# A change to a kernel

A Trainium2 kernel in raw Bass. Each change is traced through the code before it is run; then its result is given, and at the end why.

## The inputs

From the reference program:

~~~python
D_MODEL = 1024
BATCH = 1
SEQ = 512
DEPTH = 1
CHUNK = 64
N_META = 16
Q_BLOCK = 128
EPS = 1e-6
ROPE_THETA = 10000.0
CONV_W = 256
CONV_K = 3
MLA_HEADS = 8
QK_NOPE = 64
QK_ROPE = 32
QK_HEAD = QK_NOPE + QK_ROPE
V_HEAD = 64
MLA_W = MLA_HEADS * V_HEAD
Q_RANK = 256
KV_RANK = 128
RET_HEADS = 4
RET_HEAD = 64
RET_W = RET_HEADS * RET_HEAD
D_MIX = CONV_W + MLA_W + RET_W
IN_SPLITS = (CONV_W, CONV_W, CONV_W, CONV_W, Q_RANK, KV_RANK, QK_ROPE, MLA_W, RET_W, RET_W, RET_W, RET_W)
D_IN = int(np.sum(IN_SPLITS))
IN_OFFSETS = tuple(int(o) for o in np.cumsum(IN_SPLITS)[:-1])
MEM_LEN = 256
GLA_HEADS = 4
GLA_DK = D_MODEL // 8
GLA_DV = D_MODEL // 4
GLA_GATE_RANK = 16
GLA_GATE_TEMP = 16.0
GLA_CHUNK = 64
DSA_HEADS = 8
DSA_KV_HEADS = 2
DSA_HEAD_DIM = 128
IDX_HEADS = 8
IDX_DIM = 64
IDX_TOPK_MAX = 256
MEM_HEADS = 4
MEM_HEAD_DIM = D_MODEL // 4
N_GROUPS = 4
EXPERTS_PER_GROUP = 4
N_EXPERTS = N_GROUPS * EXPERTS_PER_GROUP
EXPERT_TOPK = 2
D_EXPERT = D_MODEL // 4
def setup_inputs(seed=0):
    out = dict(first_inputs(seed))
    for name, value in second_inputs(seed + 1).items():
        if name != "x":
            out[name + "_2"] = value
    return out
def setup_inputs(seed=0):
    import zlib
    import numpy as np
    out = dict(_drawn_inputs(seed))
    spreads = {}
    factors = {'conv_b': 3.946,
     'q_a_norm': 5.877,
     'kv_a_norm': 3.555,
     'q_norm': 8.0,
     'k_norm': 4.273,
     'g_mem_2': 6.32,
     'gla_norm_2': 31.957,
     'dsa_q_norm_2': 28.918,
     'dsa_k_norm_2': 26.239,
     'idx_k_norm_2': 14.692,
     'mem_q_norm_2': 8.0,
     'mem_k_norm_2': 7.805,
     'b_r1_2': 61.921,
     'b_r2_2': 56.877,
     'b_gla_a2_2': 3.387,
     'g_ffn_2': 8.0}
    for name, (base, spread) in spreads.items():
        noise = np.random.default_rng([zlib.crc32(name.encode()), seed]).standard_normal(out[name].shape)
        drawn = base * np.exp(spread * noise) if base else spread * noise
        out[name] = jnp.asarray(drawn.astype(out[name].dtype))
    for name, factor in factors.items():
        out[name] = (out[name] * factor).astype(out[name].dtype)
    return out
~~~

## The kernel

This version passes the check below. Parts that the changes do not touch are left out, as marked.

~~~python
from contextlib import ExitStack
import numpy as np
import concourse.bass as bass
from concourse import mybir
F32 = mybir.dt.float32
F32R = mybir.dt.float32r
ALU = mybir.AluOpType
ACTF = mybir.ActivationFunctionType
X = mybir.AxisListType.X
P = 128
D = 1024
KC = D // P
SEQ = 512
NT = SEQ // P
N_META = 16
L = SEQ + N_META
EPS = 1e-6
CHUNK = 64
QKN, QKR, VH = 64, 32, 64
QKH = QKN + QKR
MLA_H = 8
RET_H, RET_D = 4, 64
# ... lines 23 to 28 left out
N_EXP = 16
# ... lines 30 to 51 left out
        self.at = {}
        self.known = known.setdefault(engine, {})
        self.ends = known.setdefault(engine + " ends", {})
    def done(self, *keys):
        self.count[self.section] += 1
        for key in keys:
            assert key not in self.at, key
            self.at[key] = (self.section, self.count[self.section])
        return self.sems[self.section], 1
    def after(self, *key):
        section, value = self.known.get(key, (self.section, 1)) if not self.ends else self.known[key]
        return self.sems[section], value
def weight_items(w):
    items = {}
    def add(name, src, cols, chunks=KC, per=2):
        n = sum(b - a for a, b in cols)
        units = []
        for k0 in range(0, chunks, per):
            pieces, at = [], 0
# ... lines 71 to 187 left out
    for i, step in enumerate(these):
# ... lines 189 to 193 left out
def make_order():
# ... lines 195 to 235 left out
    first = item("w_out20")
    order += first[:8] + [("router_weights",)] + first[8:]
    tiles = [[("part", "w_out21", u, b) for u in range(KC // 2)] for b in range(NT)]
    order += tiles[0] + tiles[1] + [("ffn_tile", 0)] + tiles[2] + [("router", 0), ("ffn_tile", 1)]
# ... lines 240 to 251 left out
NORMS = {"h": "ln_w", "h2": "g_mix_2", "mem": "g_mem_2"}
def program(nc, w, out, known):
# ... lines 254 to 256 left out
    for step in order:
# ... lines 258 to 263 left out
    expert_unit = len(units)
    for e in range(N_EXP):
        units += items[f"expert{e}"] + items[f"down{e}0"] + items[f"down{e}1"]
    with ExitStack() as ctx:
# ... lines 268 to 271 left out
        def semaphore(name):
            return ctx.enter_context(nc.semaphore(name))
        ps = ctx.enter_context(nc.psum_tensor("ps", [P, 8, 512], F32))
        psf = ps[:, :, :].rearrange("p b n -> p (b n)")
# ... lines 276 to 283 left out
        x1 = sb("x1", [P, NT, D], 113)
# ... lines 285 to 290 left out
        ss = sb("ss", [P, 8, 72], 131.75)
        sm = sb("sm", [P, 4, 32], 134)
# ... lines 293 to 330 left out
        kT = sb("kT", [P, 2, L], 89)
# ... lines 332 to 393 left out
        xs_hi = sb("xs_hi", [P, NT, D], SC, F32R)
        xs_lo = sb("xs_lo", [P, NT, D], SC + 16, F32R)
# ... lines 396 to 403 left out
        combine = sb("combine", [P, NT, N_EXP + 1], SC + 57.3125)
# ... lines 405 to 437 left out
        for g, (_, _, pieces) in enumerate(units):
# ... lines 439 to 458 left out
        DVE = Progress(nc, ctx, "vector", sections, known)
        POOL = Progress(nc, ctx, "gpsimd", sections, known)
        def col(gain, n=0):
            return gains[:, GAINS[gain] + n:GAINS[gain] + n + 1]
        NORM_TILES = {"h": [(x1[:, t, :], xs[:, t, :], P) for t in range(NT)] + [(meta[:, :], metas[:, :], N_META)],
                      "h2": [(x1[:, t, :], xs[:, t, :], P) for t in range(NT)],
# ... lines 465 to 467 left out
        def turn_of(j):
            m, i = divmod(j, 2)
            return m // NT, m % NT, 2 * (m // NT) + i, i
# ... lines 471 to 478 left out
        HEAD_TILES = [(kind, t) for t in range(NT + 1) for kind in ("q", "k") if (kind, t) != ("q", NT)]
        HEAD_STATS = {("dsa", "q0"): (0, 16), ("dsa", "q1"): (16, 32), ("dsa", "k"): (32, 40),
                      ("mem", "k"): (40, 48), ("mem", "q0"): (48, 56), ("mem", "q1"): (56, 64)}
        def q_scale(tag, j):
            h, t = divmod(j, NT)
# ... lines 484 to 489 stand in the diff
            for name, row in list(GAINS.items())[part::2]:
                src = w[name][0]
                if name in ("ret_norm", "idx_k_norm_2"):
                    for half in range(2):
# ... lines 494 to 504 left out
        def split_slot(g):
            if g < expert_unit:
                n = (g - (g > router_unit)) % SPLIT_SLOTS
                return w_hi[:, n, :], w_lo[:, n, :]
            i = (g - expert_unit) % E_SLOTS
# ... lines 510 to 516 left out
        def low_by(g):
            return DVE if g == router_unit or g >= expert_unit and (g - expert_unit) % E_UNITS >= 4 else POOL
        def slot_free(g):
            if g < expert_unit:
                before = g - (g > router_unit) - SPLIT_SLOTS
                return ("unit", before + (before >= router_unit)) if before >= 0 else None
            i = g - expert_unit
            if i >= E_SLOTS:
                return "unit", g - E_SLOTS
            return ("unit", expert_unit - 1) if i < 4 else ("routed", NT - 1) if i < 8 else ("resorted", KC - 1)
# ... lines 527 to 607 left out
        def _(sp):
            for t in range(NT):
                sp.dma_start(x1[:, t, :], w["x"][0, P * t:P * (t + 1), :]).then_inc(x_in, 16)
            sp.dma_start(meta[:, :], w["meta_tokens"]).then_inc(x_in, 16)
            sp.dma_start(ident[:, :], w["c_ident"]).then_inc(const_in, 16)
            sp.dma_start(gla_mask[:, :], w["c_gla_mask"]).then_inc(const_in, 16)
            sp.dma_start(dsa_mask[:, :], w["c_dsa_mask"]).then_inc(const_in, 16)
            sp.dma_start(rope[:, :], w["c_rope"]).then_inc(rope_in, 16)
            sp.dma_start(qk_gain[:, 0, :], w["q_norm"][0].partition_broadcast(P)).then_inc(rope_in, 16)
            sp.dma_start(qk_gain[:, 1, :], w["k_norm"][0].partition_broadcast(P)).then_inc(rope_in, 16)
            for g, (chunks, n, pieces) in enumerate(units):
                if raw_before[g] is not None:
                    sp.wait_ge(*low_by(raw_before[g]).after("w_lo", raw_before[g]))
                if g == expert_unit + RAW_SLOTS:
                    for t in range(NT):
                        sp.wait_ge(*DVE.after("x", "w_out21", t))
# ... lines 624 to 630 stand in the diff
                        sp.wait_ge(*DVE.after("x", "w_out1", t))
                        sp.dma_start(out[0, P * t:P * (t + 1), :], x1[:, t, :]).then_inc(x_away, 16)
                if g == first_unit["w_out20"]:
                    sp.wait_ge(x_away, 16 * NT)
                    sp.wait_ge(*PE.after("m_O", NT * MEM_H - 1))
                    for t in range(NT):
                        sp.dma_start(x1[:, t, :], out[0, P * t:P * (t + 1), :]).then_inc(x_home, 16)
                slot = raw_slot(g)[:, 0:len(chunks) * n].rearrange("p (k n) -> p k n", n=n)
                for a, b, src in pieces:
                    sp.dma_start(slot[:, :, a:b], src).then_inc(w_landed[raw_at(g)], 16)
            for i in range(RAW_SLOTS):
                sp.wait_ge(*low_by(raw_last[RAW_SLOTS + i]).after("w_lo", raw_last[RAW_SLOTS + i]))
            for t in range(NT):
                sp.dma_start(x1[:, t, :], out[0, P * t:P * (t + 1), :]).then_inc(x_back, 16)
            for t in range(NT):
                sp.wait_ge(*DVE.after("x", LAST, t))
                sp.dma_start(out[0, P * t:P * (t + 1), :], x1[:, t, :]).then_inc(stored, 16)
            sp.wait_ge(stored, 16 * NT)
        @block.gpsimd
        def _(pool):
# ... lines 651 to 653 left out
            load_gains(pool, 0)
            fill = [0]
            def split_low(upto):
                for g in range(fill[0], upto):
                    chunks, n, _ = units[g]
# ... lines 659 to 664 stand in the diff
                                       ALU.subtract).then_inc(*POOL.done(("w_lo", g)))
                fill[0] = max(fill[0], upto)
            def mla_norm_keys(t):
                rows = P if t < NT else N_META
                at = 32 + 8 * t
                x3 = k_sb[0:rows, t, :].rearrange("p (h n) -> p h n", h=MLA_H)
                pool.wait_ge(*DVE.after("r", "head"))
                pool.tensor_tensor(x3, x3, ss[0:rows, 4, at:at + 8].unsqueeze(2).to_broadcast([rows, MLA_H, QKH]),
                                   ALU.mult).then_inc(*POOL.done(("hn1", "k", t)))
                pool.wait_ge(*POOL.after("hn1", "k", t))
                pool.tensor_tensor(x3, x3, qk_gain[0:rows, 1, :].unsqueeze(1).to_broadcast([rows, MLA_H, QKH]),
                                   ALU.mult).then_inc(*POOL.done(("hn2", "k", t)))
            for step, *a in order:
                if step == "mla_norm":
                    mla_norm_keys(a[0])
                elif step == "section":
                    POOL.section = a[0]
                    if a[0] == "experts":
                        pool.memset(all_ones[:, :], 1.0).then_inc(*POOL.done(("all_ones",)))
                elif step == "small":
                    split_low(min(expert_unit, first_unit[a[0]] + 3))
                elif step == "part" and a[2] == 0:
# ... lines 687 to 693 stand in the diff
                                       ALU.subtract).then_inc(*POOL.done(("xs_lo", t)))
        n_gain_dmas = len(GAINS) // 2 + 1
        @block.tensor
        def _(pe):
            readers = {b: [] for b in range(8)}
# ... lines 699 to 706 left out
            def small_item(name):
                (chunks, n, _), = items[name]
# ... lines 709 to 712 left out
                pe.wait_ge(*POOL.after("w_lo", g))
# ... lines 714 to 731 left out
            def operand(name):
                if name.startswith("w_uq"):
                    return cq_hi, cq_lo, 0
                if name.startswith("w_ukv"):
                    return ckv_hi[:, :].unsqueeze(1), ckv_lo[:, :].unsqueeze(1), N_META
# ... lines 737 to 741 left out
            def part(name, u, b):
                g = first_unit[name] + u
                chunks, n, _ = items[name][u]
# ... lines 745 to 747 left out
                if b == 0:
# ... lines 749 to 751 left out
                    pe.wait_ge(*POOL.after("w_lo", g))
# ... lines 753 to 763 left out
                if b == "meta":
                    for i in range(META_BLOCKS[name]):
                        for j, k in enumerate(chunks):
                            at = P * (i + (2 if name == "latent" else 0))
# ... lines 768 to 771 left out
                else:
                    for j, k in enumerate(chunks):
                        first = u == 0 and j == 0
                        last = u == last_u and j == len(chunks) - 1
                        if name in BY_FEATURE:
                            cols = slice(P * b, P * b + P)
                            mm = product(ps[:, b, :], wh[:, j, cols], wl[:, j, cols],
                                         a_hi[:, k, off:off + SEQ], a_lo[:, k, off:off + SEQ], first, last)
                        else:
                            rows = slice(off + P * b, off + P * b + P) if b < NT else slice(0, P)
                            mm = product(ps[:, b, 0:n], a_hi[:, k, rows], a_lo[:, k, rows], wh[:, j, :], wl[:, j, :],
                                         first, last)
# ... lines 784 to 786 left out
            def norm(name):
                tiles = NORM_TILES[name]
                full = [t for t in tiles if t[2] == P]
                for k in range(KC):
                    bank = 4 + k % 4
                    claim(bank, (DVE, ("lo", name, k)))
                    for i, (_, scaled, _) in enumerate(full):
# ... lines 794 to 803 left out
            def attention_transposes(tag, h, width, q_bank, k_bank, q_src, k_src):
# ... lines 805 to 808 left out
                claim(k_bank, (DVE, ("kT", tag, h)))
                claim(k_bank + 1, (DVE, ("kT", tag, h)))
# ... lines 811 to 813 left out
                tr.then_inc(*PE.done(("kT", tag, h)))
            def mla_scores(j):
                _, t, h, i = turn_of(j)
                n = P * (t + 1)
                if t == 0:
                    pe.wait_ge(*ACT.after("qT", "mla", h))
                    pe.wait_ge(*DVE.after("kT", "mla", h))
                at = score_at(t)
                if at < 5 * SEQ:
# ... lines 823 to 831 stand in the diff
                pe.wait_ge(*DVE.after("prob", "mla", j))
                claim(4, (DVE, ("PTm", "mla", j)))
                pe.transpose(ps[0:N_META, 4, 256:256 + P], prob[:, j % 3, 0:N_META], ident[:, :]).then_inc(*PE.done(("PTm", "mla", j)))
                claim(6, (ACT, ("PT", "mla", j)))
                for b in range(t + 1):
# ... lines 837 to 853 left out
            def mla_transposes(h):
# ... lines 855 to 857 left out
                attention_transposes("mla", h, QKH, 6, 4, lambda t: q_sb[:, t, QKH * h:QKH * (h + 1)],
                                     lambda t: k_sb[:, t, QKH * h:QKH * (h + 1)])
# ... lines 860 to 865 left out
            def ret_scores(h):
                pe.wait_ge(*ACT.after("qT", "ret", h))
                pe.wait_ge(*DVE.after("kT", "ret", h))
# ... lines 869 to 1045 left out
            def ffn_tile(t):
                pe.wait_ge(*DVE.after("x", "w_out21", t))
                for k in range(KC):
# ... lines 1049 to 1051 left out
                    tr = pe.transpose(ps[:, bank, P * (k % 4):P * (k % 4) + P], x1[:, t, P * k:P * k + P], ident[:, :])
# ... lines 1053 to 1066 left out
            def sort():
                pe.wait_ge(*DVE.after("hot"))
                pe.wait_ge(*POOL.after("all_ones"))
# ... lines 1070 to 1074 left out
            def combine_sorted():
                pe.wait_ge(*DVE.after("combine"))
                claim(6, (DVE, ("combine_s",)))
                for s in range(NT):
                    for t in range(NT):
                        mm = pe.matmul(ps[:, 6, (N_EXP + 1) * s:(N_EXP + 1) * (s + 1)], perm[:, t, P * s:P * s + P].bitcast(F32),
                                       combine[:, t, :], start=(t == 0), stop=(t == NT - 1), skip_group_check=True)
# ... lines 1082 to 1088 stand in the diff
                    for t in range(NT):
                        for i, x in enumerate((xs_hi, xs_lo)):
                            mm = pe.matmul(ps[:, k, :], x[:, t, P * k:P * k + P], perm[:, t, :], start=(t + i == 0),
                                           stop=(t == NT - 1 and i == 1))
                    mm.then_inc(*PE.done(("resorted", k)))
# ... lines 1094 to 1097 left out
            def down(v):
                e, s = divmod(v, NT)
                g0 = expert_unit + E_UNITS * e + 4
# ... lines 1101 to 1120 left out
            def visit(v):
                e, s = divmod(v, NT)
                g0 = expert_unit + E_UNITS * e
# ... lines 1124 to 1246 left out
                elif step == "ffn_tile":
# ... lines 1248 to 1267 left out
        def _(act):
            fill = [0]
            def split_high(upto):
                for g in range(fill[0], upto):
                    if g == router_unit:
                        continue
                    chunks, n, _ = units[g]
# ... lines 1275 to 1280 left out
            def rsqrt_start(key, v):
# ... lines 1282 to 1284 left out
                nc.scalar.activation(v[1], v[1], ACTF.Exp, scale=-0.5).then_inc(*ACT.done(("y0", *key)))
# ... lines 1286 to 1299 left out
            def norm(name):
# ... lines 1301 to 1305 left out
                for k in range(KC):
                    act.wait_ge(*PE.after("T", name, k))
                    nc.scalar.activation(hi[:, k, off:off + n], ps[:, 4 + k % 4, 0:n], ACTF.Copy,
                                         scale=col(NORMS[name], k)).then_inc(*ACT.done(("hi", name, k)))
# ... lines 1310 to 1327 left out
            def evict(name, b):
# ... lines 1329 to 1342 left out
                elif name == "latent":
                    act.wait_ge(*PE.after("acc", name, b))
                    if b == "meta":
                        nc.scalar.activation(ckv_hi[:, 0:N_META], ps[:, 4, 0:N_META], ACTF.Copy,
                                             scale=col("kv_a_norm")).then_inc(*ACT.done(("ckv_hi", "meta")))
                        nc.scalar.activation(ckv_sq[:, 0:N_META], ps[:, 4, 0:N_META],
                                             ACTF.Square).then_inc(*ACT.done(("latent_sq", "meta")))
                    elif b == 2:
                        nc.scalar.activation(ckv_sq[:, N_META:], ps[:, 2, :], ACTF.Square).then_inc(*ACT.done(("latent_sq", 2)))
                        nc.scalar.activation(ckv_hi[:, N_META:], ps[:, 2, :], ACTF.Copy,
                                             scale=col("kv_a_norm")).then_inc(*ACT.done(("ckv_hi",)))
                    else:
                        nc.scalar.activation(cq_sq[:, b, :], ps[:, b, :], ACTF.Square).then_inc(*ACT.done(("latent_sq", b)))
                        nc.scalar.activation(cq_hi[:, b, :], ps[:, b, :], ACTF.Copy,
                                             scale=col("q_a_norm", b)).then_inc(*ACT.done(("cq_hi", b)))
                elif name.startswith("w_uq"):
# ... lines 1359 to 1361 left out
                    nc.scalar.activation(q_sb[:, b, 384 * n:384 * n + 384], ps[:, b, 0:384], ACTF.Copy,
                                         scale=ss[:, 2, b:b + 1]).then_inc(*ACT.done(("q_raw", n, b)))
                elif name.startswith("w_ukv"):
# ... lines 1365 to 1367 left out
                    nc.scalar.activation(dst[:, :, 0:QKN], src[:, :, 0:QKN], ACTF.Copy,
                                         scale=ss[0:rows, 2, NT + b:NT + b + 1]).then_inc(*ACT.done(("k_raw", n, b)))
# ... lines 1370 to 1425 left out
            def resort():
                for k in range(KC):
                    act.wait_ge(*PE.after("resorted", k))
                    nc.scalar.activation(mix_hi[:, k, :], ps[:, k, :], ACTF.Copy,
                                         scale=col("g_ffn_2", k)).then_inc(*ACT.done(("s_hi", k)))
# ... lines 1431 to 1440 left out
            def visit(v):
# ... lines 1442 to 1449 left out
                nc.scalar.activation(e_silu[:, :], ps[:, v % NT, 0:D_EXP], ACTF.Silu,
                                     scale=combine_s[:, v % NT, N_EXP:N_EXP + 1]).then_inc(*ACT.done(("e_silu", v)))
# ... lines 1452 to 1461 left out
            def gla_decays(h):
# ... lines 1463 to 1466 left out
                nc.scalar.activation(gz[:, :], ps[:, 7, :], ACTF.Identity, bias=col("b_gla_a2_2", h)).then_inc(*ACT.done(("g_z", h)))
# ... lines 1468 to 1472 left out
                nc.scalar.activation(gex[:, :], gab[:, :], ACTF.Exp, scale=-1.0).then_inc(*ACT.done(("g_ex", h)))
                act.wait_ge(*ACT.after("g_ex", h))
                nc.scalar.activation(gex[:, :], gex[:, :], ACTF.Ln, bias=1.0).then_inc(*ACT.done(("g_ln", h)))
# ... lines 1476 to 1479 left out
                nc.scalar.activation(g_ke[:, s, :], glc[:, :], ACTF.Exp, scale=k).then_inc(*ACT.done(("g_e3", h)))
                nc.scalar.activation(g_qd[:, s, :], gab[:, :], ACTF.Exp, scale=k).then_inc(*ACT.done(("g_e1", h)))
                nc.scalar.activation(g_ki[:, s, :], gab[:, :], ACTF.Exp, scale=-k).then_inc(*ACT.done(("g_e2", h)))
                nc.scalar.activation(g_dec[:, s, :], gab[:, CHUNK - 1::CHUNK], ACTF.Exp, scale=k).then_inc(*ACT.done(("g_dec", h)))
# ... lines 1484 to 1486 left out
            def gla_values(h):
                for t in range(NT):
# ... lines 1489 to 1493 left out
                    at = gla_stat(h, t)
                    nc.scalar.activation(gsq[:, :], src, ACTF.Square,
                                         accum_out=ss[:, 5, at:at + 1]).then_inc(*ACT.done(("g_oss", h, t)))
            def mix(tag):
                for c in range(KC):
                    act.wait_ge(*PE.after("mixT", tag, c))
                    nc.scalar.activation(mix_hi[:, c, :], ps[:, 4 + c % 4, :], ACTF.Copy,
                                         scale=col("gla_norm_2", c % 2) if tag == "gla" else 1.0
                                         ).then_inc(*ACT.done(("mix_hi", tag, c)))
            def idx_key():
# ... lines 1504 to 1511 left out
                nc.scalar.activation(ikT[:, :], ps[:, 6, :], ACTF.Copy, scale=col("idx_k_norm_2")).then_inc(*ACT.done(("ikT",)))
# ... lines 1513 to 1519 left out
            def head_transposed(tag, c, dst, n, gain):
                act.wait_ge(*PE.after(tag, c))
                nc.scalar.activation(dst, ps[:, 4 + c % 4, 0:n], ACTF.Copy, scale=gain).then_inc(*ACT.done((tag, c)))
# ... lines 1523 to 1533 left out
            def dsa_scores(j):
                n = P * (j % NT + 1)
                act.wait_ge(*DVE.after("d_nmax", j))
                nc.scalar.activation(d_prob[:, j % 3, 0:n], d_prob[:, j % 3, 0:n], ACTF.Exp, bias=sm[:, 1, j:j + 1],
                                     scale=q_scale("dsa", j), accum_out=sm[:, 2, j:j + 1]).then_inc(*ACT.done(("d_exp", j)))
# ... lines 1539 to 1565 left out
            def mem_scores(j):
# ... lines 1567 to 1569 left out
                nc.scalar.activation(m_prob[:, j % 3, :], ps[:, 4, 0:MEM], ACTF.Exp, bias=sm[:, 1, j:j + 1],
                                     scale=q_scale("mem", j), accum_out=sm[:, 2, j:j + 1]).then_inc(*ACT.done(("m_exp", j)))
# ... lines 1572 to 1593 left out
            def mem_load():
                act.wait_ge(*PE.after("O", "mla", MLA_H // 2 * NT - 1))
                for t in range(2):
                    act.dma_start(mem_in[:, t, :], w["mem_2"][0, P * t:P * t + P, :]).then_inc(mem_landed, 16)
            def ffn_tile(t):
# ... lines 1599 to 1601 left out
                nc.scalar.activation(squares[:, :], x1[:, t, :], ACTF.Square,
                                     accum_out=ss[:, 0, t:t + 1]).then_inc(*ACT.done(("ss", "ffn", t)))
                for i in range(2):
                    act.wait_ge(*PE.after("tileT", t, i))
                    at = N_META + P * t
                    nc.scalar.activation(act_hi[:, 4 * i:4 * i + 4, at:at + P],
# ... lines 1608 to 1611 left out
                nc.scalar.activation(xs_hi[:, t, :], x1[:, t, :], ACTF.Copy).then_inc(*ACT.done(("xs_hi", t)))
            def route(part):
# ... lines 1614 to 1616 left out
                nc.scalar.activation(rt[:, 2, :], rt[:, 2, :], ACTF.Exp).then_inc(*ACT.done(("r_eg",)))
                act.wait_ge(*DVE.after("r_d"))
                nc.scalar.activation(rt[:, 9, 0:4], rt[:, 9, 0:4], ACTF.Exp).then_inc(*ACT.done(("r_ed",)))
# ... lines 1620 to 1641 left out
                act.wait_ge(*PE.after("qT", tag, h))
                if h >= 2:
                    act.wait_ge(*PE.after(*last_scores(tag, h - 2)))
                nc.scalar.activation(dst[0:width, h % 2, :], ps[0:width, bank, :], ACTF.Copy).then_inc(*ACT.done(("qT", tag, h)))
            def mla_scores(j):
# ... lines 1647 to 1653 stand in the diff
                act.wait_ge(*PE.after("PT", "mla", j))
                if j >= 2:
                    act.wait_ge(*PE.after("O", "mla", j // 2 - 1))
                nc.scalar.activation(probT[:, j % 2, 0:n], ps[:, 6, 0:n], ACTF.Copy).then_inc(*ACT.done(("PT", "mla", j)))
            def ret_start():
# ... lines 1659 to 1677 left out
            def mix_mla():
                act.wait_ge(*DVE.after("y", "mla", MLA_H // 2 - 1))
                act.wait_ge(*PE.after("O", "mla", MLA_H // 2 * NT - 1))
                for c in range(4):
                    nc.scalar.activation(mix_hi[:, 2 + c, :], z_mla[:, c, :], ACTF.Copy).then_inc(*ACT.done(("mix_hi", 2 + c)))
            def mix_ret():
                for c in range(4, 6):
                    act.wait_ge(*PE.after("mixT", 2 + c))
                    nc.scalar.activation(mix_hi[:, 2 + c, :], ps[:, 6 + c % 2, :], ACTF.Copy,
                                         scale=col("ret_norm")).then_inc(*ACT.done(("mix_hi", 2 + c)))
# ... lines 1688 to 1729 left out
                elif step == "ffn_tile":
# ... lines 1731 to 1746 left out
        def _(dve):
# ... lines 1748 to 1768 left out
            def norm(name):
# ... lines 1770 to 1775 left out
                for k in range(KC):
                    dve.wait_ge(*ACT.after("hi", name, k))
                    dve.scalar_tensor_tensor(lo[:, k, off:off + n], ps[:, 4 + k % 4, 0:n], col(NORMS[name], k),
                                             hi[:, k, off:off + n].bitcast(F32), ALU.mult,
                                             ALU.subtract).then_inc(*DVE.done(("lo", name, k)))
                if name == "h":
# ... lines 1782 to 1786 left out
                    dve.tensor_tensor(act_lo[:, :, 0:N_META], meta_t[:, :, :], act_hi[:, :, 0:N_META].bitcast(F32),
                                      ALU.subtract).then_inc(*DVE.done(("meta_lo", name)))
            def low_part(key, lo, src, hi, gain=1.0):
                return dve.scalar_tensor_tensor(lo, src, gain, hi.bitcast(F32), ALU.mult,
                                                ALU.subtract).then_inc(*DVE.done(key))
            turned = []
            def rope_turn(key, x, out, rows, heads, half, t, cos, sin):
# ... lines 1794 to 1806 left out
                dve.tensor_tensor(out[:, :, 0:half], tmp[0], tmp[1], ALU.subtract).then_inc(*DVE.done((*key, 4)))
                dve.tensor_tensor(out[:, :, half:2 * half], tmp[2], tmp[3], ALU.add).then_inc(*DVE.done((*key, 5)))
            def evict(name, b):
# ... lines 1810 to 1878 left out
                elif name.startswith(("dsa_q", "mem_q")):
# ... lines 1880 to 1883 left out
                    at = HEAD_STATS["dsa" if tag == "d" else "mem", f"q{n}"][0] + heads * b
# ... lines 1885 to 1891 left out
            def meta_add(name, u):
# ... lines 1893 to 1900 left out
                if name == "ret_qk" and u == KC // 2 - 1:
                    dve.wait_ge(*DVE.after("meta_add", name, u))
                    x3 = dst.rearrange("p (h n) -> p h n", h=RET_H)
                    rope_turn(("rope_r", NT), x3, x3, N_META, RET_H, 32, NT, cos_r, sin_r)
            def router_weights():
# ... lines 1906 to 1913 left out
                dve.tensor_tensor(router_w[:, :, 20:40], raw3, router_w[:, :, 0:20].bitcast(F32),
                                  ALU.subtract).then_inc(*DVE.done(("w_lo", g)))
            def ffn_tile(t):
                for i in range(2):
                    dve.wait_ge(*ACT.after("tile_hi", t, i))
                    at = N_META + P * t
                    dve.tensor_tensor(act_lo[:, 4 * i:4 * i + 4, at:at + P],
                                      ps[:, 4 + 2 * (t % 2) + i, :].rearrange("p (k n) -> p k n", n=P),
                                      act_hi[:, 4 * i:4 * i + 4, at:at + P].bitcast(F32),
                                      ALU.subtract).then_inc(*DVE.done(("tile_lo", t, i)))
# ... lines 1924 to 1940 left out
            def gla_decays(h):
# ... lines 1942 to 1949 left out
                dve.scalar_tensor_tensor(gz[:, :], gz[:, :], 0.0, gex[:, :], ALU.min, ALU.subtract).then_inc(*DVE.done(("g_la0", h)))
# ... lines 1951 to 1954 left out
                dve.tensor_tensor(glc[:, :].rearrange("p (c n) -> p c n", n=CHUNK),
                                  cum[:, :, CHUNK - 1:CHUNK].to_broadcast([P, 8, CHUNK]), cum,
                                  ALU.subtract).then_inc(*DVE.done(("g_lc", h)))
# ... lines 1958 to 1964 left out
            def gla_states(h):
                s = h % 2
                dve.wait_ge(*PE.after("g_att", h))
                dve.tensor_tensor(g_att[:, s, :].rearrange("p (t n) -> p t n", n=P), ps[:, 7, :].rearrange("p (t n) -> p t n", n=P),
                                  gla_mask[:, :].unsqueeze(1).to_broadcast([P, NT, P]), ALU.mult).then_inc(*DVE.done(("g_att", h)))
# ... lines 1970 to 2020 left out
            def top_round(t, i):
# ... lines 2022 to 2029 left out
                if i == TOPK // 8 - 1:
                    dve.wait_ge(*DVE.after("picked", t, TOPK // 8))
                    at = P * (t * (t + 1) // 2)
                    dve.tensor_scalar(d_mask[:, at:at + n], acc, 2 * MASKED, MASKED, ALU.is_gt, ALU.mult).then_inc(*DVE.done(("d_mask", t)))
            def scaled_heads(key, x, r, heads):
                x3 = x.rearrange("p (h n) -> p h n", h=heads)
                dve.tensor_tensor(x3, x3, r.unsqueeze(2).to_broadcast([P, heads, x3.shape[2]]),
                                  ALU.mult).then_inc(*DVE.done(key))
            def dsa_scale(part):
# ... lines 2039 to 2046 left out
                else:
                    dve.tensor_scalar(ss[:, 4, a:b], ss[:, 4, a:b], float(P) ** -0.5, None, ALU.mult).then_inc(*DVE.done(("dq_scale", part)))
            def dsa_max(j):
                t = j % NT
                n, at = P * (t + 1), P * (t * (t + 1) // 2)
# ... lines 2052 to 2054 left out
                dve.tensor_tensor_reduce(d_prob[:, j % 3, 0:n], ps[:, 4 + j % 2, 0:n], d_mask[:, at:at + n], 1.0, PICKED, ALU.add,
                                         ALU.max, sm[:, 0, j:j + 1]).then_inc(*DVE.done(("d_max", j)))
            def mem_max(j):
                dve.wait_ge(*PE.after("m_S", j))
                dve.tensor_reduce(sm[:, 0, j:j + 1], ps[:, 4, 0:MEM], X, ALU.max).then_inc(*DVE.done(("m_max", j)))
            def softmax_step(tag, j, count, largest, probs, scale):
                if j < count:
                    largest(j)
                if j:
                    dve.wait_ge(*ACT.after(tag + "_exp", j - 1))
                    dve.reciprocal(sm[:, 3, j - 1:j], sm[:, 2, j - 1:j]).then_inc(*DVE.done((tag + "_rsum", j - 1)))
# ... lines 2066 to 2071 left out
                if j:
                    dve.wait_ge(*DVE.after(tag + "_rsum", j - 1))
                    x = probs(j - 1)
                    dve.tensor_scalar(x, x, sm[:, 3, j - 1:j], None, ALU.mult).then_inc(*DVE.done((tag + "_norm", j - 1)))
# ... lines 2076 to 2081 left out
            def mem_squares():
                for i in range(4):
                    dve.wait_ge(*ACT.after("mk_sq", i))
                    at = HEAD_STATS["mem", "k"][0] + 4 * (i % 2) + 2 * (i // 2)
                    dve.tensor_reduce(ss[:, 5, at:at + 2], m_sq[:, i % 2, :].rearrange("p (h n) -> p h n", h=2), X,
                                      ALU.add).then_inc(*DVE.done(("mk_ss", i)))
            def mem_scale(part):
# ... lines 2089 to 2095 left out
                else:
                    dve.tensor_scalar(ss[:, 4, a:b], ss[:, 4, a:b], float(MEM) ** -0.5, None, ALU.mult).then_inc(*DVE.done(("mq_scale", part)))
# ... lines 2098 to 2103 left out
            def route(part):
# ... lines 2105 to 2111 left out
                def one(row):
                    return rt[:, row, 0:4].unsqueeze(2).to_broadcast([P, NT, 4])
                def first_best(x, best, key, hot, *name):
                    link(dve.tensor_reduce(rt[:, best, 0:4], x, X, ALU.max))
                    link(dve.tensor_tensor(four(key), x, one(best), ALU.is_equal))
                    link(dve.tensor_tensor(four(key), four(key), rank[:, :].unsqueeze(1).to_broadcast([P, NT, 4]), ALU.mult))
# ... lines 2118 to 2123 left out
                dve.tensor_tensor(four(2), g, one(0), ALU.subtract).then_inc(*DVE.done(("r_g",)))
                e4 = rl[:, :, 4:20].rearrange("p t (g e) -> p t e g", g=4)
                c4 = combine[:, :, 0:N_EXP].rearrange("p t (g e) -> p t e g", g=4)
                hot_g = four(3).unsqueeze(2).to_broadcast([P, NT, 4, 4])
# ... lines 2128 to 2132 left out
                dve.tensor_tensor(rt[:, 9, 0:4], rt[:, 10, 0:4], rt[:, 5, 0:4], ALU.subtract).then_inc(*DVE.done(("r_d",)))
# ... lines 2134 to 2140 left out
                link(dve.tensor_copy(combine[:, :, N_EXP:N_EXP + 1], ss[:, 2, 0:4].unsqueeze(2)))
# ... lines 2142 to 2144 left out
                dve.tensor_tensor(c4, hot_g, four(7).unsqueeze(3).to_broadcast([P, NT, 4, 4]),
                                  ALU.mult).then_inc(*DVE.done(("combine",)))
            def sort():
# ... lines 2148 to 2150 left out
                    ins.then_inc(*DVE.done(("sort", step_at[0])))
                    dve.wait_ge(*DVE.after("sort", step_at[0]))
                def by_tile(row):
                    return so[:, row, :].rearrange("p (g t) -> p t g", g=4)
                def by_group(row):
# ... lines 2156 to 2161 stand in the diff
                link(dve.tensor_tensor(so[:, 3, :], so[:, 2, :], so[:, 1, :], ALU.subtract))
                dve.tensor_tensor(by_tile(4), ps[:, 6, 0:16].rearrange("p (t g) -> p t g", g=4), by_tile(3),
                                  ALU.add).then_inc(*DVE.done(("counts",)))
                dve.wait_ge(*DVE.after("counts"))
                link(dve.tensor_tensor(by_tile(4), by_tile(4), hot, ALU.mult))
# ... lines 2167 to 2171 left out
                link(dve.tensor_tensor(by_group(6), by_group(2)[:, :, NT - 1:NT].to_broadcast([P, 4, NT]),
                                       iota[:, 0:SEQ:P].unsqueeze(1).to_broadcast([P, 4, NT]), ALU.is_gt))
                link(dve.tensor_tensor(by_group(7), by_group(3)[:, :, 0:1].to_broadcast([P, 4, NT]),
                                       iota[:, P - 1:SEQ:P].unsqueeze(1).to_broadcast([P, 4, NT]), ALU.is_le))
# ... lines 2176 to 2216 left out
            def hid_low(v):
                dve.wait_ge(*ACT.after("hid_hi", v))
                dve.scalar_tensor_tensor(hid_lo[:, v % NT, :], ps[:, 4, 0:D_EXP], 1.0, hid_hi[:, v % NT, :].bitcast(F32),
                                         ALU.mult, ALU.subtract).then_inc(*DVE.done(("hid_lo", v)))
# ... lines 2221 to 2226 left out
            def split_low(upto):
                for g in range(fill[0], upto):
                    if low_by(g) is DVE:
                        hi, lo = split_slot(g)
                        dve.wait_ge(*ACT.after("w_hi", g))
                        dve.tensor_tensor(lo, raw_slot(g), hi.bitcast(F32),
                                          ALU.subtract).then_inc(*DVE.done(("w_lo", g)))
                fill[0] = max(fill[0], upto)
            def unsort():
                for s in range(NT):
                    dve.wait_ge(*ACT.after("y_hi", s))
                    dve.tensor_tensor(y_lo[:, s, :], y_exp[:, s, :], y_hi[:, s, :].bitcast(F32),
                                      ALU.subtract).then_inc(*DVE.done(("y_lo", s)))
# ... lines 2240 to 2246 left out
            def conv():
                for b in range(2):
# ... lines 2249 to 2253 left out
                    for j in (1, 0):
                        dve.wait_ge(*DVE.after(f"cy{j + 1}", b))
                        at = N_META - 2 + j
                        dve.scalar_tensor_tensor(y, cu[:, b, at:at + SEQ], col("conv_w", 2 * j + b), y, ALU.mult,
# ... lines 2258 to 2275 left out
            def mla_sums():
# ... lines 2277 to 2280 left out
                for t in range(NT + 1):
# ... lines 2282 to 2284 left out
                    k3 = k_sb[0:rows, t, :].rearrange("p (h n) -> p h n", h=MLA_H)
                    dve.tensor_copy(k3[:, :, QKN:QKH], kr[0:rows, t, :].unsqueeze(1).to_broadcast([rows, MLA_H, QKR])
                                    ).then_inc(*DVE.done(("kr_in", t)))
                for i, (kind, t) in enumerate(HEAD_TILES):
                    rows = P if t < NT else N_META
                    dve.wait_ge(*ACT.after("hsq", kind, t))
                    at = (0 if kind == "q" else 32) + 8 * t
                    dve.tensor_reduce(ss[0:rows, 5, at:at + 8], sq[0:rows, i % 2, :].rearrange("p (h n) -> p h n", h=MLA_H), X,
                                      ALU.add).then_inc(*DVE.done(("hss", kind, t)))
# ... lines 2294 to 2299 stand in the diff
                    if kind == "q" and t == NT:
# ... lines 2301 to 2309 stand in the diff
                    else:
                        dve.wait_ge(*POOL.after("hn2", "k", t))
                    rope_turn(("rope_m", kind, t), x3[:, :, QKN:QKH], x3[:, :, QKN:QKH], rows, MLA_H, QKR // 2, t, cos_m, sin_m)
            def k_transposed(tag, h, width, dst, bank):
                dve.wait_ge(*PE.after("kT", tag, h))
                if h >= 2:
                    dve.wait_ge(*PE.after(*last_scores(tag, h - 2)))
                dve.tensor_copy(dst[0:width, h % 2, :],
                                psf[0:width, (bank + 1) * SEQ - N_META:(bank + 2) * SEQ]).then_inc(*DVE.done(("kT", tag, h)))
            def mla_scores(j):
                n = P * (turn_of(j)[1] + 1)
                at = score_at(turn_of(j)[1])
                dve.wait_ge(*PE.after("S", "mla", j))
                if j == 0:
                    dve.wait_ge(mask_in, 16)
                if j >= 3:
                    dve.wait_ge(*PE.after("PT", "mla", j - 3))
# ... lines 2327 to 2333 stand in the diff
                dve.wait_ge(*ACT.after("exp", "mla", j))
                dve.reciprocal(sm[:, 3, j:j + 1], sm[:, 2, j:j + 1]).then_inc(*DVE.done(("rsum", "mla", j)))
                dve.wait_ge(*DVE.after("rsum", "mla", j))
                x = prob[:, j % 3, 0:N_META + n]
                dve.tensor_scalar(x, x, sm[:, 3, j:j + 1], None, ALU.mult).then_inc(*DVE.done(("prob", "mla", j)))
# ... lines 2339 to 2359 left out
            def ret_norm():
# ... lines 2361 to 2367 left out
                for t in range(NT):
                    y = y_ret[:, t, :].rearrange("p (h n) -> p h n", h=RET_H)
                    dve.tensor_tensor(y, y, ss[:, 4, 4 * t:4 * t + 4].unsqueeze(2).to_broadcast([P, RET_H, RET_D]),
# ... lines 2371 to 2423 left out
        for engine, p in (("tensor", PE), ("scalar", ACT), ("vector", DVE), ("gpsimd", POOL)):
            known[engine] = p.at
            known[engine + " ends"] = p.count
def constants():
# ... lines 2428 to 2440 left out
    cm, sm = tables(QKR)
# ... lines 2442 to 2479 left out
~~~

## The check

Each version is built for the chip and then run in the instruction-level simulator with its race detector on. The run must end, and the outputs must be finite and agree with the reference within bounds. A version can fail by a data race, a semaphore race, a deadlock, NaN or inf, wrong values, a read of memory that it has not written, or a refusal by the build. The simulator fills memory that was never written with NaN and refuses most reads of bytes that still belong to an earlier tile.

## Change 1, to the kernel above

~~~diff
--- before.py
+++ after.py
@@ -484,6 +484,9 @@
             heads = 4 if tag == "dsa" else 2
             at = HEAD_STATS[tag, f"q{h // heads}"][0] + heads * t + h % heads
             return ss[:, 4, at:at + 1]
+        def mla_scale(j):
+            _, t, h, _ = turn_of(j)
+            return ss[:, 4, 8 * t + h:8 * t + h + 1]
         def gla_stat(h, t):
             return 8 * (h // 2) + 2 * t + h % 2
         def load_gains(eng, part):
@@ -624,7 +627,8 @@
                         sp.dma_start(out[0, P * t:P * (t + 1), :], x1[:, t, :]).then_inc(spilled, 16)
                     sp.wait_ge(spilled, 16 * NT)
                     sp.wait_ge(*ACT.after("xs_hi", NT - 1))
-                    sp.wait_ge(*POOL.after("xs_lo", NT - 1))
+                    sp.wait_ge(*POOL.after("xs_lo", NT - 2))
+                    sp.wait_ge(*DVE.after("xs_lo", NT - 1))
                     sp.wait_ge(*PE.after("tileT", NT - 1))
                 if g == first_unit["mem_kv1"]:
                     for t in range(NT):
@@ -659,6 +663,8 @@
                     a = len(chunks) * n
                     if low_by(g) is DVE:
                         continue
+                    if g == expert_unit:
+                        pool.wait_ge(*DVE.after("combine"))
                     pool.wait_ge(*ACT.after("w_hi", g))
                     hi, lo = split_slot(g)
                     pool.tensor_tensor(lo[:, 0:a], raw_slot(g)[:, 0:a], hi[:, 0:a].bitcast(F32),
@@ -687,7 +693,7 @@
                     split_low(min(expert_unit, first_unit[a[0]] + (4 if a[0] == "w_out21" else a[1] + 3)))
                 elif step == "weights":
                     split_low(min(len(units), expert_unit + a[0]))
-                elif step == "ffn_tile":
+                elif step == "ffn_tile" and a[0] < NT - 1:
                     t = a[0]
                     pool.wait_ge(*ACT.after("xs_hi", t))
                     pool.tensor_tensor(xs_lo[:, t, :], x1[:, t, :], xs_hi[:, t, :].bitcast(F32),
@@ -823,9 +829,10 @@
                     claim(4, (DVE, ("max", "mla", j)))
                 claim(5, (DVE, ("max", "mla", j)))
                 q = qT[0:QKH, i, P * t:P * t + P]
-                pe.matmul(psf[:, at:at + N_META], q, kT[0:QKH, i, 0:N_META], start=True, stop=True)
-                at += N_META
-                pe.matmul(psf[:, at:at + n], q, kT[0:QKH, i, N_META:N_META + n], start=True,
+                first = N_META if t == NT - 1 else 0
+                if first:
+                    pe.matmul(psf[:, at:at + first], q, kT[0:QKH, i, 0:first], start=True, stop=True)
+                pe.matmul(psf[:, at + first:at + N_META + n], q, kT[0:QKH, i, first:N_META + n], start=True,
                           stop=True).then_inc(*PE.done(("S", "mla", j)))
             def mla_turn(j):
                 _, t, h, i = turn_of(j)
@@ -1082,7 +1089,7 @@
                 mm.then_inc(*PE.done(("combine_s",)))
             def resort():
                 for t in range(NT):
-                    pe.wait_ge(*POOL.after("xs_lo", t))
+                    pe.wait_ge(*(POOL if t < NT - 1 else DVE).after("xs_lo", t))
                     pe.wait_ge(*DVE.after("perm", t))
                 for k in range(KC):
                     claim(k, (DVE, ("s_lo", k)))
@@ -1647,7 +1654,7 @@
                 n = P * (turn_of(j)[1] + 1)
                 act.wait_ge(*DVE.after("nmax", "mla", j))
                 x = prob[:, j % 3, 0:N_META + n]
-                nc.scalar.activation(x, x, ACTF.Exp, bias=sm[:, 1, j:j + 1], scale=float(QKH) ** -0.5,
+                nc.scalar.activation(x, x, ACTF.Exp, bias=sm[:, 1, j:j + 1], scale=mla_scale(j),
                                      accum_out=sm[:, 2, j:j + 1]).then_inc(*ACT.done(("exp", "mla", j)))
             def mla_turn(j):
                 n = P * (turn_of(j)[1] + 1)
@@ -2156,6 +2163,9 @@
                     return so[:, row, :].rearrange("p (g t) -> p g t", g=4)
                 hot = rt[:, 3, :].rearrange("p (t g) -> p t g", g=4)
                 link(dve.memset(so[:, 0, :], 1.0))
+                dve.wait_ge(*ACT.after("xs_hi", NT - 1))
+                dve.tensor_tensor(xs_lo[:, NT - 1, :], x1[:, NT - 1, :], xs_hi[:, NT - 1, :].bitcast(F32),
+                                  ALU.subtract).then_inc(*DVE.done(("xs_lo", NT - 1)))
                 dve.wait_ge(*PE.after("counts"))
                 link(dve.tensor_copy(by_tile(1), ps[:, 6, 16:32].rearrange("p (t g) -> p t g", g=4)))
                 link(dve.tensor_tensor_scan(so[:, 2, :], so[:, 0, :], so[:, 1, :], 0.0, ALU.mult, ALU.add))
@@ -2294,6 +2304,8 @@
                 dve.wait_ge(*DVE.after("hss", "k", NT))
                 mean(("head",), ss[:, 3, 0:72], ss[:, 5, 0:72], QKH)
                 rsqrt_finish(("head",), ss[:, 3, 0:72], ss[:, 4, 0:72], ss[:, 5, 0:72])
+                dve.tensor_scalar(ss[:, 4, 0:32], ss[:, 4, 0:32], float(QKH) ** -0.5, None, ALU.mult).then_inc(*DVE.done(("head_scale",)))
+                dve.wait_ge(*DVE.after("head_scale"))
             def mla_norm(t):
                 rows = P if t < NT else N_META
                 for kind, x in (("q", q_sb), ("k", k_sb)):
@@ -2301,9 +2313,6 @@
                         continue
                     x3 = x[0:rows, t, :].rearrange("p (h n) -> p h n", h=MLA_H)
                     if kind == "q":
-                        r = ss[0:rows, 4, 8 * t:8 * t + 8].unsqueeze(2).to_broadcast([rows, MLA_H, QKH])
-                        dve.tensor_tensor(x3, x3, r, ALU.mult).then_inc(*DVE.done(("hn1", "q", t)))
-                        dve.wait_ge(*DVE.after("hn1", "q", t))
                         dve.tensor_tensor(x3, x3, qk_gain[0:rows, 0, :].unsqueeze(1).to_broadcast([rows, MLA_H, QKH]),
                                           ALU.mult).then_inc(*DVE.done(("hn2", "q", t)))
                         dve.wait_ge(*DVE.after("hn2", "q", t))
@@ -2327,7 +2336,7 @@
                 dve.tensor_tensor_reduce(prob[:, j % 3, 0:N_META + n], psf[:, at:at + N_META + n], mla_mask[:, SEQ - n:L], 1.0, PICKED,
                                          ALU.add, ALU.max, sm[:, 0, j:j + 1]).then_inc(*DVE.done(("max", "mla", j)))
                 dve.wait_ge(*DVE.after("max", "mla", j))
-                dve.tensor_scalar(sm[:, 1, j:j + 1], sm[:, 0, j:j + 1], -float(QKH) ** -0.5, None,
+                dve.tensor_scalar(sm[:, 1, j:j + 1], sm[:, 0, j:j + 1], mla_scale(j), -1.0, ALU.mult,
                                   ALU.mult).then_inc(*DVE.done(("nmax", "mla", j)))
             def mla_prob(j):
                 n = P * (turn_of(j)[1] + 1)
~~~

### Trace

1. The diff, in order:
- `mla_scale(j)`: a `[P,1]` view of `ss` row 4, column `8t+h`.
- SP, before units that follow `RAW_SLOTS` expert units: waits POOL `xs_lo` 2 and DVE `xs_lo` 3.
- POOL `split_low`: at `expert_unit`, a wait on DVE `combine`.
- POOL `ffn_tile`: tiles 0 to 2 only.
- PE `mla_scores`: the 16-column meta matmul only for t=3; otherwise one matmul. PSUM banks 4 and 5.
- PE `resort`: tile 3's low part awaited from DVE.
- ACT exp: scale becomes a pointer.
- DVE `sort`: writes `xs_lo[:, 3, :]`.
- DVE `mla_sums`: multiplies `ss[:, 4, 0:32]` by 96^-0.5, then waits.
- DVE `mla_norm`: `hn1 q` and its wait are removed.
- DVE nmax: pointer scalar times -1.0.

2. Are the columns of `mla_scale` the right ones? `turn_of(j)` gives m=j//2, t=m%4, h=2(m//4)+i. j=0: t=0, h=0, column 0. j=13: m=6, t=2, h=3, column 19. j=31: m=15, t=3, h=7, column 31. `mla_sums` puts q statistics at `at = (0 if kind == "q" else 32) + 8 * t`, eight heads wide. Column 8t+h matches in each trip, and `ss` has 72 columns.

3. Does the added multiply touch the key scales? POOL reads `ss[0:rows, 4, at:at + 8]` with at=32+8t, so 32 to 71. The multiply covers 0 to 31. The bytes are disjoint, so POOL released by `("r","head")` does not race it.

4. Does the multiply read finished values? It follows `rsqrt_finish(("head",), ...)` directly, and a DVE read after a DVE write needs a semaphore, as the Trainium skill's VectorE page says. The end of `rsqrt_finish` is left out. The removed `hn1 q` read the same row with no wait of its own inside `mla_norm`, which suggests a closing wait in the helper, but steps between could also supply it. The printed lines show no violation; this stays a small open point. The multiply's own result is closed by `dve.wait_ge(*DVE.after("head_scale"))`.

5. What went with `hn1 q`? Its completion ordered q_sb for `hn2 q`. Now `hn2 q` is the first DVE write to q_sb. The ACT squares read q_sb before, and `dve.wait_ge(*ACT.after("hsq", kind, t))` covers every tile inside `mla_sums`, each square coming after the raw eviction it reads. `hn2 q` still precedes the rope with its own wait. Printed POOL lines name only `("hn1","k",t)`.

6. Is the algebra the same? Old q was q·r·gain, then rope. The factor r is constant per row and head and commutes with gain, rope, transpose and the dot product. Scores are now larger by 1/r, and exp receives r·96^-0.5. nmax is max·scale·(-1). r is positive, so the maximum remains the maximum and the exponent is at most 0. The mask is added before the scale, so its effect is also multiplied by r. The constant of `mla_mask` is left out; DSA likewise adds its mask before `q_scale`. A modest mask would be a risk, but nothing printed shows one.

7. Operands: `dve.tensor_scalar(..., mla_scale(j), -1.0, ALU.mult, ALU.mult)` has one pointer and one immediate, both legal. ACT takes scale and bias as `[128,1]` pointers. ACT's read of `ss` is ordered after `head_scale` because its nmax wait names a later DVE instruction, issued after DVE waited for `head_scale`.

8. Can row 4 be overwritten while turns still read it? `ret_norm` uses `ss[:, 4, 4 * t:4 * t + 4]`, columns 0 to 15. If retention statistics are formed between `mla_sums` and turn 31, the scales are lost. The order lines are left out. If retention follows MLA, DVE's last `mla_prob` has waited for the exp, and ACT writes row 4 after its own exps. `mem_load` waiting for the last MLA output would fit successive phases. Nothing shown interleaves them.

9. Does the merged score matmul cross a bank? For t=2 it writes 16+384=400 columns; t=0 writes 144; both fit 512 from a bank start. For t=3, 16+512=528 must split. `if at < 5 * SEQ` claims bank 4 conditionally, which fits `score_at(3)`=2544 and 2560 otherwise. At t=3: 2544 to 2559 in bank 4, then 2560 to 3071 in bank 5. At t<3: 2560 to 2959, bank 5 alone. `score_at` itself is left out; a start at 2544 for t<3 would leave the conditional pointless. The key slice 0:N_META+n is the concatenation of the two old slices. The signal sits on the last matmul, and matmuls complete in order.

10. Who writes `xs_lo[:, 3, :]` before it is read? DVE in `sort`, after `ACT.after("xs_hi", NT - 1)`. PE `resort` chooses DVE for t=3, `.after("xs_lo", t)`. x1 tile 3 must survive until then: SP now waits `DVE.after("xs_lo", NT - 1)` before loading units that replace x1. DVE wrote x1 itself, and `ffn_tile` waits on it earlier. Both readers of the old POOL key for tile 3 are changed.

11. Does the SP wait close a cycle? SP stalls before expert unit `RAW_SLOTS` until DVE reaches `sort`. x1 is 16 KiB and a 2-chunk unit of 512 columns is 4 KiB, so four units look likely to come earlier. Trouble would need ACT or DVE to await a later expert unit before `sort`. Whether steps `weights` stand between router and sort is left out. The slot rule releases units 4 to 7 on `("routed", NT - 1)`, so such splits could stand near the routing; their position cannot be read. This is the chief open deadlock.

12. Does POOL's `combine` wait close a cycle? `combine` comes from DVE `route`, with ACT exps. POOL owes `all_ones`, which PE's `sort` needs. It is issued at the section change to experts; if the expert split came before it and DVE's sort came before combine, they would lock. The split into expert units is reached only by step `weights`. PE resort needs POOL tiles 0 to 2, issued in `ffn_tile`. Expert units 0 to 3 wait on `w_lo` only at experts or at slot reuse, later. No printed cycle.

13. New neighbours in DVE `sort`: the memset is linked (it waits), the subtraction touches other bytes, and the wait for counts follows. The subtraction reads three SBUF tensors spanning all partitions from 0, which is legal.

14. Weighing: the printed lines give no certain fault. The open points are the weights order against the SP wait, the lifetime of row 4, and the mask size. The riskiest new access is DVE's late read of x1 tile 3, closed by SP's `sp.wait_ge(*DVE.after("xs_lo", NT - 1))`. The forecast is a pass, with deadlock as the likeliest alternative.

Verdict before the run: it passes the check (chance of passing: 69 in 100).

### Result

The version passed the check.

## Why change 1 passed

A near version failed with a data race:

~~~text
RaceCondition: Single-core race (core 0)
WRITE(raw_more_50) without proper synchronization with prior op READ(x1_57) which is Pool instruction #186, but this WRITE is only synchronized with Pool instructions through #185. The current op is SDMA packets on HWDGE queue of SP (qSPDynamicHW) engines 0,1,2,3,4,5,6,7,8,9,10,11,12,13,14,15 (#192 on engine 0).
Prior Instruction I-1169 :  PL TensorTensor wait:S[scalar_done_experts]>=11 out=[dt.float32r@xs_lo_163_set:[[4096, 128], [1, 1024]]] in=[dt.float32@x1_57_set:[[4096, 128], [1, 1024]], dt.float32@xs_hi_162_set:[[4096, 128], [1, 1024]]] op=AluOpType.subtract  update:S[gpsimd_done_experts]++1
[cut]
~~~

From that version to this one:

~~~diff
--- before.py
+++ after.py
@@ -628,4 +628,5 @@
                     sp.wait_ge(spilled, 16 * NT)
                     sp.wait_ge(*ACT.after("xs_hi", NT - 1))
+                    sp.wait_ge(*POOL.after("xs_lo", NT - 2))
                     sp.wait_ge(*DVE.after("xs_lo", NT - 1))
                     sp.wait_ge(*PE.after("tileT", NT - 1))
~~~

`raw_more` reuses the bytes of `x1`, so from `g == expert_unit + RAW_SLOTS` on, an SP weight load may start only when every reader of `x1` is done. Before the change, `POOL.after("xs_lo", NT - 1)` covered all four Pool subtractions. The change gives tile 3 to DVE, while `a[0] < NT - 1` leaves tiles 0, 1 and 2 on Pool, so two engines must be waited for.

The near version had only the DVE wait. DVE's subtraction waits for `ACT.after("xs_hi", NT - 1)`, a key that says nothing of Pool. PE's waits on Pool's `xs_lo` stand in `resort`, and no printed SP wait at this point depends on them. The message fits: the `raw_more_50` write is ordered with Pool only through #185, while #186, a TensorTensor into `xs_lo` that reads `x1_57`, is not ordered before it. It prints no tile offset; #186 is tile 0, Pool's first.

The one added line, `sp.wait_ge(*POOL.after("xs_lo", NT - 2))`, supplies the missing order; the DVE line covers tile 3. The rule is in the code and the message: a DMA overwriting shared bytes must wait for every engine's last read. The Trainium skill adds that engines are ordered only by semaphores.

The trace in hindsight. Step 10 is nearest to the cause: it traces the `x1` lifetime but closes it with the DVE wait for tile 3. Step 1 lists the Pool wait for tile 2, yet no later step tests it, and step 14 credits only the DVE line.

Step 13, "reads three SBUF tensors": it reads two, `x1` and `xs_hi`, and writes `xs_lo`. Step 5, "name only ("hn1","k",t)": Pool also signals `("hn2", "k", t)`.

Steps 4, 6, 8, 9, 11 and 12 leaned on left-out lines: the end of `rsqrt_finish`, the mask value, the order, `score_at` and the places of the `weights` steps. The pass settles these doubts for the simulator and the test's inputs; a chip run was not run.

To carry over. When one tile of a per-tile job moves to another engine, check that each overwrite of the shared source waits both for the new engine and for the old engine's last remaining tile.
